# A change to a kernel

A Trainium2 kernel in Tile. Each change is traced through the code before it is run; then its result is given, and at the end why.

## The inputs

From the reference program:

~~~python
D_MODEL = 2048
BATCH = 1
SEQ = 256
DEPTH = 2
MIX_WIDTH = D_MODEL
DN_HEADS = 8
DN_HEAD_DIM = 128
DN_WIDTH = DN_HEADS * DN_HEAD_DIM
DN_CHUNK = 64
SHORT_CONV = 4
POOL_WINDOWS = (2, 4, 8, 16)
POOL_GROUPS = len(POOL_WINDOWS)
POOL_WIDTH = MIX_WIDTH - DN_WIDTH
POOL_GROUP_DIM = POOL_WIDTH // POOL_GROUPS
EVEN_IN = 4 * DN_WIDTH + 2 * DN_HEADS + POOL_WIDTH
CONF_WIDTH = D_MODEL
CONF_WIN = 31
D_FF = 4 * D_MODEL
N_EVEN = (DEPTH + 1) // 2
N_ODD = DEPTH // 2
EPS = 1e-6
kernel_name = 'hybrid_deltanet_pool_conformer_trunk'
_drawn_inputs = setup_inputs
def setup_inputs(seed: int = 0) -> dict:
    key = jax.random.key(seed)
    ks = jax.random.split(key, 24)
    f32 = jnp.float32
    def nrm(k, shape, fan_in):
        return jax.random.normal(k, shape, f32) * fan_in ** -0.5
    def gain(k, shape):
        return 1.0 + 0.05 * jax.random.normal(k, shape, f32)
    dt = jnp.exp(jax.random.uniform(ks[9], (N_EVEN, DN_HEADS), f32, math.log(1e-3), math.log(1e-1)))
    return {
        'x': jax.random.normal(ks[0], (BATCH, SEQ, D_MODEL), f32),
        'norm_mix_pre': gain(ks[1], (DEPTH, D_MODEL)),
        'norm_mix_post': gain(ks[2], (DEPTH, D_MODEL)),
        'norm_mlp_pre': gain(ks[3], (DEPTH, D_MODEL)),
        'norm_mlp_post': gain(ks[4], (DEPTH, D_MODEL)),
        'even_w_in': nrm(ks[5], (N_EVEN, D_MODEL, EVEN_IN), D_MODEL),
        'even_conv': nrm(ks[6], (N_EVEN, SHORT_CONV, 3 * DN_WIDTH), SHORT_CONV),
        'even_a_log': jnp.log(jax.random.uniform(ks[8], (N_EVEN, DN_HEADS), f32, 1.0, 16.0)),
        'even_dt_bias': dt + jnp.log(-jnp.expm1(-dt)),
        'even_dn_norm': gain(ks[10], (N_EVEN, DN_HEAD_DIM)),
        'even_pool_w': nrm(ks[11], (N_EVEN, POOL_GROUPS, POOL_GROUP_DIM, POOL_GROUP_DIM), POOL_GROUP_DIM),
        'even_pool_scale': gain(ks[12], (N_EVEN, POOL_WIDTH)),
        'even_w_out': nrm(ks[13], (N_EVEN, MIX_WIDTH, D_MODEL), MIX_WIDTH),
        'odd_w_in': nrm(ks[14], (N_ODD, D_MODEL, 2 * CONF_WIDTH), D_MODEL),
        'odd_dw': nrm(ks[15], (N_ODD, CONF_WIN, CONF_WIDTH), CONF_WIN),
        'odd_dw_b': 0.02 * jax.random.normal(ks[16], (N_ODD, CONF_WIDTH), f32),
        'odd_ln_g': gain(ks[17], (N_ODD, CONF_WIDTH)),
        'odd_ln_b': 0.02 * jax.random.normal(ks[18], (N_ODD, CONF_WIDTH), f32),
        'odd_w_out': nrm(ks[19], (N_ODD, CONF_WIDTH, D_MODEL), CONF_WIDTH),
        'mlp_w_up': nrm(ks[20], (DEPTH, D_MODEL, D_FF), D_MODEL),
        'mlp_w_down': nrm(ks[21], (DEPTH, D_FF, D_MODEL), D_FF),
    }
def setup_inputs(seed=0):
    import zlib
    import numpy as np
    out = dict(_drawn_inputs(seed))
    spreads = {}
    factors = {'odd_dw_b': 2.668, 'odd_ln_b': 5.446}
    for name, (base, spread) in spreads.items():
        noise = np.random.default_rng([zlib.crc32(name.encode()), seed]).standard_normal(out[name].shape)
        drawn = base * np.exp(spread * noise) if base else spread * noise
        out[name] = __import__('jax').numpy.asarray(drawn.astype(out[name].dtype))
    for name, factor in factors.items():
        out[name] = (out[name] * factor).astype(out[name].dtype)
    return out
~~~

## The kernel

This version passes the check below.

~~~python
from contextlib import ExitStack
import concourse.bass as bass
import concourse.tile as tile
from concourse import mybir
from concourse._compat import with_exitstack
F32 = mybir.dt.float32
F32R = mybir.dt.float32r
AF = mybir.ActivationFunctionType
ALU = mybir.AluOpType
PSUM = bass.MemoryType.PSUM
P = 128
SEQ = 256
D = 2048
KT = D // P
HEADS = 8
EPS = 1e-6
BIG = 1e30
WINDOWS = (2, 4, 8, 16)
LEVELS = (4, 8, 16, 32, 64)
V_MIX_PRE, V_MLP_PRE = 0, 32
V_CONV = 64
V_DNN = V_CONV + 96
V_PSC = V_DNN + 1
V_DW = V_PSC + 8
V_DWB = V_DW + 32 * KT
V_LNG = V_DWB + KT
V_LNB = V_LNG + KT
V_COLS = V_LNB + KT
ALL, HI, LO = slice(0, 2 * SEQ), slice(0, SEQ), slice(SEQ, 2 * SEQ)
PAD = 31
ROW = PAD + SEQ
@with_exitstack
def trunk_kernel(ctx: ExitStack, tc: tile.TileContext, x_in, xT, vec, posts, ab, cst, msk, inv,
                 ew, eba, epw, ewo, ow, owo, mu, md, out):
    nc = tc.nc
    cp = ctx.enter_context(tc.tile_pool(name="cp", bufs=1))
    wp = ctx.enter_context(tc.tile_pool(name="wp", bufs=3))
    sp = ctx.enter_context(tc.tile_pool(name="sp", bufs=2))
    pp = ctx.enter_context(tc.tile_pool(name="pp", bufs=4, space=PSUM))
    dp = ctx.enter_context(tc.tile_pool(name="dp", bufs=2, space=bass.MemoryType.DRAM))
    def operand_b():
        halves = [cp.tile([P, KT // 2, 2 * SEQ], F32R, tag=f"op_b{i}", name=f"op_b{i}") for i in range(2)]
        return lambda k, sl: halves[k // (KT // 2)][:, k % (KT // 2), sl]
    op_a_tile = cp.tile([P, KT, 2 * SEQ], F32R, name="op_a")
    def op_a(k, sl):
        return op_a_tile[:, k, sl]
    vecs = cp.tile([P, V_COLS], F32, name="vecs")
    csts = cp.tile([P, 6, P], F32, name="csts")
    abs_ = cp.tile([P, 16], F32, name="abs_")
    invs = cp.tile([P, 4, 16], F32, name="invs")
    msks = cp.tile([P, 9, P], mybir.dt.uint8, name="msks")
    ident, triu, ones, pos, neg, blk = (csts[:, i, :] for i in range(6))
    mhalf = cp.tile([P, 1], F32, name="mhalf")
    nc.gpsimd.memset(mhalf, -0.5)
    def big(shape, dt=F32):
        return cp.tile(shape, dt, tag="big", name="big")
    def v(col, n=1):
        return vecs[:, col:col + n]
    def sc(shape, tag, dt=F32, bufs=2, pool=sp):
        return pool.tile(shape, dt, tag=tag, name=tag, bufs=bufs)
    def bank(tag):
        return pp.tile([P, 2 * SEQ], F32, tag=tag, name=tag, bufs=4 if tag == "mm" else 2)
    def act(out_, in_, func=AF.Identity, scale=1.0, bias=0.0, **kw):
        return nc.scalar.activation(out_, in_, func, bias=bias, scale=scale, **kw)
    def stt(out_, a, s, b, op0=ALU.mult, op1=ALU.mult):
        return nc.vector.scalar_tensor_tensor(out_, a, s, b, op0=op0, op1=op1)
    def pin(ins):
        return tc.keep_in_program_order(ins)
    def mm(ps, lhsT, rhs, start=True, stop=True):
        nc.tensor.matmul(ps, lhsT, rhs, start=start, stop=stop)
    def pair(ap):
        return ap.rearrange("p (c t) -> p c t", c=2)
    def both(mask):
        return mask.unsqueeze(1).to_broadcast([P, 2, P])
    spare_pool, turn = [None], [0]
    def load(src, pinned=False):
        pool, extra = wp, {}
        turn[0] = (turn[0] + 1) % 4
        if turn[0] == 0 and spare_pool[0] is not None:
            pool, extra = spare_pool[0], {"bufs": 1}
        w = wp.tile([P, D], F32, tag="w", name="w", bufs=2)
        nc.sync.dma_start(w, src)
        wh = pool.tile([P, D], F32R, tag="wh", name="wh", **extra)
        wl = pool.tile([P, D], F32R, tag="wl", name="wl", **extra)
        ins = nc.scalar.copy(wh, w)
        if pinned:
            pin(ins)
        def low(pinned=False):
            ins = nc.vector.tensor_sub(wl, w, wh.bitcast(F32))
            if pinned:
                pin(ins)
            return wh, wl
        return low
    def weights(src):
        return load(src)() if isinstance(src, bass.AP) else src
    def merged(ps, wh, wl, op, n):
        for k in range(n):
            a = wh[:, k * P:(k + 1) * P]
            mm(ps, a, op(k, HI), start=k == 0, stop=False)
            mm(ps, a, op(k, LO), start=False, stop=False)
            mm(ps, wl[:, k * P:(k + 1) * P], op(k, HI), start=False, stop=k == n - 1)
    def gemm(src, op):
        wh, wl = weights(src)
        ps = bank("mm")
        merged(ps[:, :SEQ], wh, wl, op, KT)
        return ps[:, :SEQ]
    def gemm2(src, op):
        wh, wl = weights(src)
        ps = bank("mm")
        for k in range(KT):
            mm(ps, wh[:, k * P:(k + 1) * P], op(k, ALL), start=k == 0, stop=False)
            mm(ps[:, :SEQ], wl[:, k * P:(k + 1) * P], op(k, HI), start=False, stop=k == KT - 1)
        s = sc([P, SEQ], "hl")
        nc.scalar.copy(s, ps[:, SEQ:])
        return ps[:, :SEQ], s
    def gemm_t(srcs, op, order=(0, 1, 2, 3)):
        ps = [bank("mm"), bank("mm")]
        for q in order:
            wh, wl = weights(srcs[q])
            for kk in range(4):
                k = 4 * q + kk
                h, l = wh[:, 512 * kk:512 * kk + 512], wl[:, 512 * kk:512 * kk + 512]
                for c in range(2):
                    xh, xl = (op(k, slice(s + c * P, s + (c + 1) * P)) for s in (0, SEQ))
                    mm(ps[c], xh, h, start=k == 4 * order[0], stop=False)
                    mm(ps[c], xh, l, start=False, stop=False)
                    mm(ps[c], xl, h, start=False, stop=k == 4 * order[-1] + 3)
        return ps
    def split(op, k, src, scale=1.0):
        first = act(op(k, HI), src, scale=scale)
        hi = op(k, HI).bitcast(F32)
        if isinstance(scale, float):
            return first, nc.vector.tensor_sub(op(k, LO), src, hi)
        return first, stt(op(k, LO), src, scale, hi, op1=ALU.subtract)
    def rsqrt(dst, m):
        nc.gpsimd.tensor_tensor(dst, m, mhalf.to_broadcast(m.shape), op=ALU.pow)
        return dst
    def spread(col):
        ps = bank("sm")
        for c in range(2):
            mm(ps[:, c * P:(c + 1) * P], col[:, c:c + 1].to_broadcast([P, P]), ident)
        r = sc([P, SEQ], "rrow")
        nc.scalar.copy(r, ps[:, :SEQ])
        return r
    def channel_sums(acc):
        ps = bank("sm")
        for c in range(2):
            mm(ps[:, c * P:(c + 1) * P], acc[:, c * P:(c + 1) * P], ones)
        return pair(ps[:, :SEQ])[:, :, 0]
    def mean(src, scale, add):
        m = sc([P, 2], "mc", bufs=4)
        nc.vector.tensor_scalar(m, src, scale, add, op0=ALU.mult, op1=ALU.add)
        return m
    def square_into(acc, src, first, pool):
        if first:
            act(acc, src, AF.Square)
        else:
            s = sc([P, SEQ], "sq", pool=pool)
            act(s, src, AF.Square)
            nc.vector.tensor_add(acc, acc, s)
    def gains(i, pool):
        g = pool.tile([P, D], F32, tag="gains", name="gains", bufs=1)
        nc.sync.dma_start(g, posts[i:i + 1, :].to_broadcast([P, D]))
        return g
    def reload(src, pool):
        x = pool.tile([P, 2, D], F32, name="x")
        for c in range(2):
            nc.sync.dma_start(x[:, c, :], src[:, c, :])
        return x
    def post_norm(x, mix, rr, g_next=None, ahead=()):
        def update(lo, hi):
            for c in range(2):
                xs = x[:, c, lo * P:hi * P]
                pin(stt(xs, mix[:, c, lo * P:hi * P], rr[:, c:c + 1], xs, op1=ALU.add))
                if g_next is None:
                    nc.sync.dma_start(out[:, c, lo * P:hi * P], xs)
        def operand(lo, hi):
            for k in range(lo, hi):
                ps = bank(("sm", "ch")[k % 2])
                for c in range(2):
                    nc.tensor.transpose(ps[:, c * P:(c + 1) * P], x[:, c, k * P:(k + 1) * P], ident)
                for ins in split(op_a, k, ps[:, :SEQ], scale=v(g_next + k)):
                    pin(ins)
        if g_next is None:
            for b in range(4):
                update(4 * b, 4 * b + 4)
            return
        parts = ((0, 2), (2, 4), (4, 8), (8, 12), (12, 16))
        ready = [weights(src) for src in ahead[:-1]]
        last = load(ahead[-1], pinned=True)
        update(*parts[0])
        for i, part in enumerate(parts):
            if i + 1 < len(parts):
                update(*parts[i + 1])
            operand(*part)
            if i == 1:
                ready.append(last(pinned=True))
        return ready
    def rms(ss):
        s = sc([P, 2], "mc", bufs=4)
        pin(nc.vector.tensor_reduce(s, ss, axis=mybir.AxisListType.X, op=ALU.add))
        m = sc([P, 2], "mc", bufs=4)
        pin(nc.vector.tensor_scalar(m, s, 1.0 / D, EPS, op0=ALU.mult, op1=ALU.add))
        return rsqrt(sc([P, 2], "rc"), m)
    def mean_square(x, junk):
        ss = sc([P, 2], "mc", bufs=4)
        for c in range(2):
            pin(act(junk[:, c, :], x[:, c, :], AF.Square, accum_out=ss[:, c:c + 1]))
        return mean(ss, 1.0 / D, EPS)
    def project_out(src, op_b, g, order):
        mix = big([P, 2, D])
        ss = sc([P, 2, 4], "ss8")
        for b in range(4):
            ps = gemm_t(src[b], op_b, order)
            for c in range(2):
                j = sc([P, 512], "j5")
                act(j, ps[c], AF.Square, accum_out=ss[:, c, b:b + 1])
            for c in range(2):
                if b == 3 and c == 1:
                    rr = rms(ss)
                ins = nc.vector.tensor_mul(mix[:, c, 512 * b:512 * b + 512], ps[c], g[:, 512 * b:512 * b + 512])
                if b == 3:
                    pin(ins)
        return mix, rr
    def mlp(layer, r2, g, ready):
        mix = big([P, 2, D])
        ss = sc([P, 2, 4], "ss8")
        for piece in range(4):
            op_b = operand_b()
            for n in range(KT):
                hh, s = gemm2(ready.pop(0) if ready else mu[layer, piece * KT + n], op_a)
                h = sc([P, SEQ], "h")
                nc.vector.tensor_add(h, hh, s)
                f = sc([P, SEQ], "f")
                stt(f, h, 0.0, h, op0=ALU.max)
                split(op_b, n, f)
            for b in range(4):
                ps = gemm_t(md[layer, piece, b], op_b)
                for c in range(2):
                    m = mix[:, c, 512 * b:512 * b + 512]
                    if piece == 0:
                        nc.scalar.copy(m, ps[c])
                        continue
                    nc.vector.tensor_add(m, ps[c], m)
                    if piece == 3:
                        j = sc([P, 512], "j5")
                        act(j, m, AF.Square, scale=r2[:, c:c + 1], accum_out=ss[:, c, b:b + 1])
                if piece == 3:
                    for c in range(2):
                        m = mix[:, c, 512 * b:512 * b + 512]
                        if b == 3 and c == 1:
                            rr = rms(ss)
                        ins = stt(m, m, r2[:, c:c + 1], g[:, 512 * b:512 * b + 512])
                        if b == 3:
                            pin(ins)
        return mix, rr
    def first_operand(ep):
        acc = sc([P, SEQ], "acc", pool=ep, bufs=1)
        xqs = []
        for i in range(4):
            xq = sc([P, 4, SEQ], "xq", pool=ep, bufs=4)
            nc.sync.dma_start(xq, xT[:, 4 * i:4 * i + 4, :])
            xqs.append(xq)
        for k in range(KT):
            split(op_a, k, xqs[k // 4][:, k % 4, :], scale=v(V_MIX_PRE + k))
        for k in range(KT):
            square_into(acc, xqs[k // 4][:, k % 4, :], k == 0, ep)
        mraw = ep.tile([P, 9, P], F32, name="mraw", bufs=1)
        nc.gpsimd.dma_start(mraw, msk)
        nc.gpsimd.tensor_copy(msks, mraw)
        return spread(rsqrt(sc([P, 2], "rc"), mean(channel_sums(acc), 1.0 / D, EPS)))
    def gate_weights():
        w = wp.tile([P, D], F32, tag="w", name="w", bufs=2)
        nc.sync.dma_start(w[:, :KT * 16], eba)
        wv = w[:, :KT * 16].rearrange("p (k m) -> p k m", m=16)
        wh = wp.tile([P, D], F32R, tag="wh", name="wh")
        wl = wp.tile([P, D], F32R, tag="wl", name="wl")
        nc.vector.memset(wh.bitcast(F32), 0.0)
        nc.gpsimd.memset(wl.bitcast(F32), 0.0)
        whv = wh.rearrange("p (k m) -> p k m", m=P)[:, :, :16]
        nc.scalar.copy(whv, wv)
        nc.vector.tensor_sub(wl.rearrange("p (k m) -> p k m", m=P)[:, :, :16], wv, whv.bitcast(F32))
        return wh, wl
    def gates(r, wh, wl, ep):
        ps = bank("mm")
        merged(ps[:, :SEQ], wh, wl, op_a, KT)
        row = sc([16, SEQ], "t1", pool=ep)
        nc.vector.tensor_mul(row, ps[:16, :SEQ], r[:16, :])
        pt = bank("sm")
        for c in range(2):
            nc.tensor.transpose(pt[:, 16 * c:16 * c + 16], row[:, c * P:(c + 1) * P], ident[:16, :16])
        bt = sc([P, 2, 16], "bt", pool=ep, bufs=1)
        nc.vector.tensor_copy(bt, pt[:, :32].rearrange("p (c j) -> p c j", c=2))
        def small(tag):
            return sc([P, 2, HEADS], tag, pool=ep, bufs=1)
        al = sc([P, HEADS], "al", pool=ep, bufs=1)
        act(al, abs_[:, :HEADS], AF.Exp)
        beta, nbeta, g = small("beta"), small("nbeta"), small("g")
        act(beta, bt[:, :, :HEADS], AF.Exp, scale=-1.0)
        nc.vector.tensor_scalar_add(beta, beta, 1.0)
        nc.vector.reciprocal(beta, beta)
        nc.vector.tensor_scalar_mul(nbeta, beta, -1.0)
        a, e, z, z2, q = small("ga"), small("ge"), small("gz"), small("gz2"), small("gq")
        nc.vector.tensor_add(a, bt[:, :, HEADS:], abs_[:, HEADS:].unsqueeze(1).to_broadcast([P, 2, HEADS]))
        stt(e, a, -1.0, a, op1=ALU.max)
        act(e, e, AF.Exp, scale=-1.0)
        nc.vector.tensor_scalar_add(z, e, 2.0)
        nc.vector.reciprocal(z, z)
        nc.vector.tensor_mul(z, z, e)
        nc.vector.tensor_mul(z2, z, z)
        nc.vector.tensor_scalar_mul(q, z2, 1.0 / 17.0)
        for n in (15, 13, 11, 9, 7, 5, 3):
            stt(q, q, 1.0 / n, z2, op0=ALU.add)
        stt(q, q, 1.0, z, op0=ALU.add)
        nc.vector.tensor_scalar_max(a, a, 0.0)
        stt(a, q, 2.0, a, op1=ALU.add)
        stt(g, a, -1.0, al.unsqueeze(1).to_broadcast([P, 2, HEADS]))
        gf = g.rearrange("p c h -> p (c h)")
        ps = bank("sm")
        mm(ps[:, :16], triu, gf)
        mm(ps[:, 16:32], ones, gf)
        gc, ngc, eg, ek, be = small("gc"), small("ngc"), small("eg"), small("ek"), small("be")
        gcv = ps[:, :16].rearrange("p (c h) -> p c h", c=2)
        nc.vector.tensor_copy(gc, gcv)
        nc.vector.tensor_scalar_mul(ngc, gcv, -1.0)
        nc.vector.tensor_add(ek, ps[:, 16:32].rearrange("p (c h) -> p c h", c=2), ngc)
        act(eg, gc, AF.Exp)
        act(ek, ek, AF.Exp)
        nc.vector.tensor_mul(be, beta, eg)
        em = big([P, 2, HEADS, 2, P])
        for h in range(HEADS):
            ps = bank("sm")
            for c in range(2):
                mm(ps[:, c * P:(c + 1) * P], g[:, c, h:h + 1].to_broadcast([P, P]), triu)
            for i, mask in enumerate((pos, neg)):
                t = sc([P, 2, P], "t2", pool=ep, bufs=3)
                nc.vector.tensor_add(t, pair(ps[:, :SEQ]), both(mask))
                for c in range(2):
                    if i == 0:
                        act(em[:, 0, h, c, :], t[:, c, :], AF.Exp, scale=-1.0, bias=gc[:, c, h:h + 1])
                    else:
                        act(em[:, 1, h, c, :], t[:, c, :], AF.Exp, bias=ngc[:, c, h:h + 1])
        return em, beta, nbeta, eg, ek, be
    def conv4(n, r, ep):
        ps = gemm(ew[n], op_a)
        s = sc([P, SEQ], "t1", pool=ep)
        nc.vector.tensor_mul(s, ps, r)
        a = sc([P, SEQ], "t2", pool=ep, bufs=3)
        act(a, s, scale=v(V_CONV + 4 * n + 3))
        for d in (1, 2, 3):
            stt(a[:, d:], s[:, :SEQ - d], v(V_CONV + 4 * n + 3 - d), a[:, d:], op1=ALU.add)
        o = sc([P, SEQ], "kvq", pool=ep, bufs=6)
        act(o, a, AF.Silu)
        return o
    def flip(src):
        ps = bank("sm")
        for c in range(2):
            s = src[:, c, :] if len(src.shape) == 3 else src[:, c * P:(c + 1) * P]
            nc.tensor.transpose(ps[:, c * P:(c + 1) * P], s, ident)
        return pair(ps[:, :SEQ])
    def sumsq(src, ep, scale=None):
        ss = sc([P, 2], "ss")
        for c in range(2):
            j = sc([P, P], "jj", pool=ep, bufs=1)
            act(j, src[:, c, :], AF.Square, scale=1.0 if scale is None else scale[:, c:c + 1],
                accum_out=ss[:, c:c + 1])
        return ss
    def heads(h0, r, ep, scr, obs, em, beta, nbeta, eg, ek, be):
        def t3(tag, bufs=2):
            return sc([P, 2, P], tag, pool=ep, bufs=bufs)
        def t2(tag, bufs=1):
            return sc([P, P], tag, pool=ep, bufs=bufs)
        def quad(ap):
            return ap.rearrange("p (i t) -> p i t", i=4)
        def all4(mask):
            return mask.unsqueeze(1).to_broadcast([P, 4, P])
        kns, knTs = [], []
        a, aT, b, t = (scr[:, i] for i in range(4))
        spare = [scr[:, 6], scr[:, 7]]
        def keys():
            for h in (h0, h0 + 1):
                kT = conv4(HEADS + h, r, ep)
                kt = flip(kT)
                rk = rsqrt(sc([P, 2], "rk"), mean(sumsq(kt, ep), 1.0, EPS))
                kn, knT = t3("kn", 4), t3("knT", 4)
                for c in range(2):
                    act(kn[:, c, :], kt[:, c, :], scale=rk[:, c:c + 1])
                nc.scalar.copy(knT, flip(kn))
                kns.append(kn)
                knTs.append(knT)
        fronts = []
        def front():
            for hh in range(2):
                h, kn, knT = h0 + hh, kns[hh], knTs[hh]
                vt = flip(conv4(2 * HEADS + h, r, ep))
                vb = t3("vb", 4)
                for c in range(2):
                    act(vb[:, c, :], vt[:, c, :], scale=beta[:, c, h:h + 1])
                qT = conv4(h, r, ep)
                rq = rsqrt(sc([P, 2], "rq", bufs=4), mean(sumsq(flip(qT), ep), float(P), EPS * P))
                ps = bank("sm")
                at = t3("at", 4)
                for c in range(2):
                    mm(ps[:, c * P:(c + 1) * P], knT[:, c, :], qT[:, c * P:(c + 1) * P])
                nc.vector.tensor_mul(at, pair(ps[:, :SEQ]), em[:, 1, h, :, :])
                zp = gemm(ew[3 * HEADS + h], op_a)
                zs = sc([P, SEQ], "zs", pool=ep, bufs=4)
                nc.vector.tensor_mul(zs, zp, r)
                act(zs, zs, AF.Silu)
                fronts.append((vb, qT, rq, at, zs))
        def inverse(tT):
            ps = bank("ch")
            for i in range(4):
                knT = knTs[i // 2][:, i % 2, :]
                mm(ps[:, i * P:(i + 1) * P], knT, knT)
            for i in range(4):
                h, c = h0 + i // 2, i % 2
                stt(a[:, i, :], ps[:, i * P:(i + 1) * P], nbeta[:, c, h:h + 1], em[:, 0, h, c, :])
            ps = bank("ch")
            for i in range(4):
                nc.tensor.transpose(ps[:, i * P:(i + 1) * P], a[:, i, :], ident)
            nc.scalar.copy(aT, quad(ps))
            bT, xs = spare
            nc.vector.tensor_mul(b, a, all4(blk))
            nc.vector.tensor_mul(bT, aT, all4(blk))
            nc.vector.tensor_add(t, b, all4(ident))
            nc.vector.tensor_add(tT, bT, all4(ident))
            ps = bank("ch")
            for i in range(4):
                mm(ps[:, i * P:(i + 1) * P], b[:, i, :], bT[:, i, :])
            nc.scalar.copy(xs, quad(ps))
            pq, pr = bank("ch"), bank("ch")
            for i in range(4):
                mm(pq[:, i * P:(i + 1) * P], xs[:, i, :], t[:, i, :])
            for i in range(4):
                mm(pr[:, i * P:(i + 1) * P], t[:, i, :], xs[:, i, :])
            nc.vector.tensor_add(t, t, quad(pq))
            nc.vector.tensor_add(tT, tT, quad(pr))
            for lv in range(len(LEVELS)):
                last = lv == len(LEVELS) - 1
                px = bank("ch")
                xs = spare[lv % 2]
                for i in range(4):
                    mm(px[:, i * P:(i + 1) * P], aT[:, i, :], t[:, i, :])
                nc.scalar.copy(xs, quad(px))
                if not last:
                    pq = bank("ch")
                    for i in range(4):
                        mm(pq[:, i * P:(i + 1) * P], tT[:, i, :], xs[:, i, :])
                    nc.vector.copy_predicated(t, all4(msks[:, lv, :]), quad(pq))
                pr = bank("ch")
                for i in range(4):
                    mm(pr[:, i * P:(i + 1) * P], xs[:, i, :], tT[:, i, :])
                nc.vector.copy_predicated(tT, all4(msks[:, 4 + lv, :]), quad(pr))
        def finish(tT):
            for hh in range(2):
                h, kn = h0 + hh, kns[hh]
                vb, qT, rq, at, zs = fronts[hh]
                i0, i1 = 2 * hh, 2 * hh + 1
                kd, kb = t2("kd"), t2("kb")
                act(kd, kn[:, 0, :], scale=ek[:, 0, h:h + 1])
                act(kb, kn[:, 1, :], scale=be[:, 1, h:h + 1])
                vn, st, nw = t3("vn"), t2("st", 2), t2("nw", 2)
                ps = bank("sm")
                mm(ps[:, :P], tT[:, i0, :], vb[:, 0, :])
                mm(ps[:, P:2 * P], kb, tT[:, i1, :])
                nc.scalar.copy(vn[:, 0, :], ps[:, :P])
                act(nw, ps[:, P:2 * P], scale=-1.0)
                ps = bank("sm")
                mm(ps[:, :P], kd, vn[:, 0, :])
                nc.scalar.copy(st, ps[:, :P])
                ps = bank("sm")
                mm(ps[:, :P], tT[:, i1, :], vb[:, 1, :], stop=False)
                mm(ps[:, :P], nw, st, start=False)
                nc.scalar.copy(vn[:, 1, :], ps[:, :P])
                o = t3("o")
                ps = bank("sm")
                mm(ps[:, :P], at[:, 0, :], vn[:, 0, :])
                mm(ps[:, P:2 * P], qT[:, P:], st)
                mm(ps[:, 2 * P:3 * P], at[:, 1, :], vn[:, 1, :])
                nc.scalar.copy(o[:, 0, :], ps[:, :P])
                act(o[:, 1, :], ps[:, P:2 * P], scale=eg[:, 1, h:h + 1])
                nc.vector.tensor_add(o[:, 1, :], ps[:, 2 * P:3 * P], o[:, 1, :])
                ss = sumsq(o, ep, scale=rq)
                ro = rsqrt(sc([P, 2], "ro"), mean(ss, 1.0 / P, EPS))
                nc.vector.tensor_mul(ro, ro, rq)
                for c in range(2):
                    act(o[:, c, :], o[:, c, :], scale=ro[:, c:c + 1])
                oT = flip(o)
                y = sc([P, SEQ], "y", pool=ep)
                stt(pair(y), oT, v(V_DNN), pair(zs))
                split(obs, h, y)
        return keys, front, inverse, finish
    def pooling(r, ep, op_b):
        wh, wl = weights(epw)
        pool = big([P, 2 * len(WINDOWS), 2 * SEQ], F32R)
        for g, win in enumerate(WINDOWS):
            pl = lambda k, sl, g=g: pool[:, 2 * g + k, sl]
            for j in range(2):
                ps = gemm(ew[4 * HEADS + 2 * g + j], op_a)
                b = sc([P, 16 + SEQ], "t1", pool=ep)
                nc.gpsimd.memset(b[:, :16], 0.0)
                nc.vector.tensor_mul(b[:, 16:], ps, r)
                cur, d = b, 1
                while d < win:
                    nxt = sc([P, 16 + SEQ], "t2", pool=ep, bufs=3)
                    lo = 2 * d - 1
                    nc.vector.tensor_add(nxt[:, lo:], cur[:, lo:], cur[:, lo - d:16 + SEQ - d])
                    cur, d = nxt, 2 * d
                m = sc([P, SEQ], "zs", pool=ep, bufs=4)
                nc.vector.tensor_mul(m[:, :16], cur[:, 16:32], invs[:, g, :])
                nc.vector.tensor_sub(m[:, :16], m[:, :16], b[:, 16:32])
                stt(m[:, 16:], cur[:, 32:], 1.0 / win, b[:, 32:], op1=ALU.subtract)
                split(pl, j, m)
            for j in range(2):
                ps = bank("mm")
                a = [w[:, 512 * g:512 * g + 512].rearrange("p (k j m) -> p k j m", k=2, j=2)[:, :, j, :]
                     for w in (wh, wl)]
                for k in range(2):
                    mm(ps[:, :SEQ], a[0][:, k, :], pl(k, HI), start=k == 0, stop=False)
                    mm(ps[:, :SEQ], a[0][:, k, :], pl(k, LO), start=False, stop=False)
                    mm(ps[:, :SEQ], a[1][:, k, :], pl(k, HI), start=False, stop=k == 1)
                split(op_b, HEADS + 2 * g + j, ps[:, :SEQ], scale=v(V_PSC + 2 * g + j))
    def even():
        with tc.tile_pool(name="fp", bufs=2) as fp:
            wh, wl = gate_weights()
            r = first_operand(fp)
        with tc.tile_pool(name="ep", bufs=2) as ep:
            gs = gates(r, wh, wl, ep)
            scr = cp.tile([P, 8, 4, P], F32, tag="op_b1", name="scr")
            lower = cp.tile([P, KT // 2, 2 * SEQ], F32R, tag="op_b0", name="op_b0")
            rounds = [heads(h, r, ep, scr, lambda k, sl: lower[:, k, sl], *gs) for h in range(0, HEADS, 2)]
            rounds[0][0]()
            for i, (_, front, inverse, finish) in enumerate(rounds):
                front()
                if i + 1 < len(rounds):
                    rounds[i + 1][0]()
                with tc.high_priority():
                    inverse(scr[:, 4 + i % 2])
                    finish(scr[:, 4 + i % 2])
            upper = cp.tile([P, KT // 2, 2 * SEQ], F32R, tag="op_b1", name="op_b1")
            def op_b(k, sl):
                return (lower if k < KT // 2 else upper)[:, k % (KT // 2), sl]
            pooling(r, ep, op_b)
        return op_b
    def odd(r, ready):
        with tc.tile_pool(name="op", bufs=2) as op:
            ys = big([P, KT, SEQ])
            acs, acq = sc([P, SEQ], "acs", pool=op, bufs=1), sc([P, SEQ], "acq", pool=op, bufs=1)
            ky, sq = sc([P, SEQ], "ky", pool=op, bufs=1), sc([P, SEQ], "sq15", pool=op, bufs=1)
            warm = sc([P, 1], "warm", pool=op, bufs=1)
            taps = v(V_DW, 32 * KT).rearrange("p (n i) -> p n i", n=KT)
            def gated(n):
                ps = gemm(ready.pop(0) if ready else ow[KT + n], op_a)
                sg = sc([P, SEQ], "sg", pool=op)
                nc.vector.tensor_mul(sg, ps, r)
                act(sg, sg, AF.Sigmoid)
                nc.vector.tensor_mul(sg, sg, r)
                ps = gemm(ready.pop(0) if ready else ow[n], op_a)
                u = sc([P, ROW], "u", pool=op)
                nc.gpsimd.memset(u[:, :PAD], 0.0)
                nc.vector.tensor_mul(u[:, PAD:], ps, sg)
                ud = dp.tile([P, ROW], F32, tag="ud", name="ud")
                nc.sync.dma_start(ud, u)
                us = sc([P, 4, ROW], "us", pool=op, bufs=3)
                nc.sync.dma_start(us.rearrange("p g t -> p (g t)")[:, :4 * ROW - 3],
                                    bass.AP(tensor=ud.tensor, offset=ud.offset,
                                            ap=[[1, 4], [4 * ROW, 32], [1, 4 * ROW - 3]]))
                return us
            def convolved(n, us):
                wd = sc([P, 32, 32], "wd", pool=op)
                nc.vector.tensor_mul(wd, taps[:, n, :].unsqueeze(2).to_broadcast([P, 32, 32]),
                                     dia.unsqueeze(1).to_broadcast([P, 32, 32]))
                ps = bank("sm")
                for i in range(8):
                    for g in range(4):
                        nc.tensor.matmul(ps[32 * g:32 * g + 32, :SEQ], wd[:, 8 * g + i, :],
                                         us[:, g, PAD - 3 - 4 * i:PAD - 3 - 4 * i + SEQ],
                                         start=i == 0, stop=i == 7, tile_position=(0, 32 * g))
                a = ys[:, n, :]
                bias = v(V_DWB + n)
                if n == 0:
                    act(a, ps[:, :SEQ], bias=bias)
                    pk = bank("sm")
                    mm(pk[:, :SEQ], ones, a)
                    act(ky, pk[:, :SEQ], scale=1.0 / P)
                    nc.vector.tensor_sub(a, a, ky)
                    nc.vector.tensor_copy(acs, a)
                    act(acq, a, AF.Square)
                    return
                stt(a, ps[:, :SEQ], bias, ky, op0=ALU.add, op1=ALU.subtract)
                s = sq if n == KT - 1 else sc([P, SEQ], "sq", pool=op)
                act(s, a, AF.Square)
                if n < KT - 1:
                    nc.vector.tensor_add(acs, acs, a)
                    nc.vector.tensor_add(acq, acq, s)
            def totals(acc, last):
                ps = bank("ch")
                for c in range(2):
                    t = slice(c * P, (c + 1) * P)
                    mm(ps[:, t], acc[:, t], ones, stop=False)
                    mm(ps[:, t], last[:, t], ones, start=False)
                return pair(ps[:, :SEQ])[:, :, 0]
            lag = []
            for n in range(KT):
                lag.append((n, gated(n)))
                if len(lag) == 3:
                    convolved(*lag.pop(0))
            pin(act(warm, mhalf, AF.Silu))
            while lag:
                convolved(*lag.pop(0))
            last = ys[:, KT - 1, :]
            mc, vc = sc([P, 2], "mc", bufs=4), sc([P, 2], "mc", bufs=4)
            pin(nc.vector.tensor_scalar(mc, totals(acs, last), 1.0 / D, 0.0, op0=ALU.mult, op1=ALU.add))
            pin(nc.vector.tensor_scalar(vc, totals(acq, sq), 1.0 / D, EPS, op0=ALU.mult, op1=ALU.add))
            m2 = sc([P, 2], "rk")
            pin(nc.vector.tensor_mul(m2, mc, mc))
            pin(nc.vector.tensor_sub(vc, vc, m2))
            rc = rsqrt(sc([P, 2], "rc"), vc)
            mr = sc([P, 2], "rk")
            pin(nc.vector.tensor_mul(mr, mc, rc))
            rows = bank("sm")
            for i, col in enumerate((rc, mr)):
                for c in range(2):
                    mm(rows[:, i * SEQ + c * P:i * SEQ + (c + 1) * P], col[:, c:c + 1].to_broadcast([P, P]), ident)
            op_b = operand_b()
            def scaled(n):
                a = ys[:, n, :]
                pin(nc.vector.tensor_mul(a, a, rows[:, :SEQ]))
                pin(nc.vector.tensor_sub(a, a, rows[:, SEQ:]))
                pin(act(a, a, AF.Silu, scale=v(V_LNG + n), bias=v(V_LNB + n)))
            scaled(0)
            for n in range(KT):
                if n + 1 < KT:
                    scaled(n + 1)
                for ins in split(op_b, n, ys[:, n, :]):
                    pin(ins)
        return op_b
    nc.gpsimd.dma_start(vecs, vec)
    nc.gpsimd.dma_start(csts, cst)
    nc.gpsimd.dma_start(abs_, ab)
    nc.gpsimd.dma_start(invs, inv)
    dia = cp.tile([P, 32], F32, name="dia")
    nc.vector.tensor_add(dia, ident[:, :32], ident[:, 32:64])
    nc.vector.tensor_add(dia, dia, ident[:, 64:96])
    nc.vector.tensor_add(dia, dia, ident[:, 96:])
    xd = dp.tile([P, 2, D], F32, name="xd", bufs=1)
    r = ready = None
    for layer in range(2):
        if layer == 0:
            op_b = even()
        else:
            op_b = odd(r, ready)
        with tc.tile_pool(name="xp", bufs=1) as xp:
            spare_pool[0], turn[0] = xp, 0
            g = gains(2 * layer, xp)
            x = reload(x_in if layer == 0 else xd, xp)
            mix, rr = project_out(ewo if layer == 0 else owo, op_b, g, (2, 3, 0, 1) if layer == 0 else (0, 1, 2, 3))
            ready = post_norm(x, mix, rr, V_MLP_PRE + KT * layer, [mu[layer, n] for n in range(4)])
            r2 = mean_square(x, mix)
            nc.vector.reciprocal(r2, r2)
            g = gains(2 * layer + 1, xp)
            mix, rr = mlp(layer, r2, g, ready)
            if layer == 0:
                ready = post_norm(x, mix, rr, V_MIX_PRE + KT, [ow[KT], ow[0], ow[KT + 1]])
                r = spread(rsqrt(sc([P, 2], "rc"), mean_square(x, mix)))
                nc.gpsimd.dma_start(xd, x)
            else:
                post_norm(x, mix, rr)
            spare_pool[0] = None
def kernel(**inputs):
    import numpy as np
    import concourse.bacc as bacc
    from concourse.bass_utils import run_bass_kernel_spmd
    a = {k: np.asarray(val) for k, val in inputs.items()}
    def tiled(w):
        k, n = w.shape
        return w.reshape(k // P, P, n // P, P).transpose(2, 1, 0, 3).reshape(n // P, P, k)
    def col(w):
        return w.reshape(-1, P).T
    dw = np.concatenate([a["odd_dw"][0][::-1], np.zeros((1, D), np.float32)])
    dw = dw.reshape(8, 4, KT, 4, 32)[:, ::-1].transpose(1, 4, 2, 3, 0).reshape(P, KT * 32)
    vec = np.concatenate(
        [col(a["norm_mix_pre"]), col(a["norm_mlp_pre"]),
         a["even_conv"][0].reshape(4, 24, P).transpose(2, 1, 0).reshape(P, 96),
         a["even_dn_norm"][0][:, None], col(a["even_pool_scale"][0]), dw,
         col(a["odd_dw_b"][0]), col(a["odd_ln_g"][0]), col(a["odd_ln_b"][0])], axis=1)
    posts = np.stack([a[n][i] for i in range(2) for n in ("norm_mix_post", "norm_mlp_post")])
    ab = np.broadcast_to(np.concatenate([a["even_a_log"][0], a["even_dt_bias"][0]]), (P, 16))
    i, j = np.arange(P)[:, None], np.arange(P)[None, :]
    cst = np.stack([i == j, i <= j, np.ones((P, P)), BIG * (i <= j), -BIG * (j < i), i // 4 == j // 4],
                   axis=1).astype(np.float32)
    low = [(i // (2 * s) == j // (2 * s)) & (i % (2 * s) >= s) & (j % (2 * s) < s) for s in LEVELS]
    msk = np.stack(low[:4] + [m.T for m in low], axis=1).astype(np.float32)
    inv = np.stack([1.0 / np.minimum(np.arange(1, 17), w) for w in WINDOWS]).astype(np.float32)
    inv = np.broadcast_to(inv, (P, 4, 16))
    w_in = a["even_w_in"][0]
    eba = w_in[:, 4096:4112].reshape(KT, P, 16).transpose(1, 0, 2).reshape(P, KT * 16)
    w_in = np.concatenate([w_in[:, :4096], w_in[:, 4112:]], axis=1)
    epw = a["even_pool_w"][0].reshape(4, 2, P, 256).transpose(2, 0, 1, 3).reshape(P, D)
    w_odd = a["odd_w_in"][0].reshape(D, 2 * KT, 4, 32).transpose(0, 1, 3, 2).reshape(D, 2 * D)
    def blocks(w):
        return w.reshape(4, 4, P, 4, 512).transpose(3, 0, 2, 1, 4).reshape(4, 4, P, D)
    x = a["x"][0]
    arrays = {
        "x_in": x.reshape(2, P, D).transpose(1, 0, 2),
        "xT": x.T.reshape(KT, P, SEQ).transpose(1, 0, 2),
        "vec": vec, "posts": posts, "ab": ab, "cst": cst, "msk": msk, "inv": inv,
        "ew": tiled(w_in), "eba": eba, "epw": epw, "ewo": blocks(a["even_w_out"][0]),
        "ow": tiled(w_odd), "owo": blocks(a["odd_w_out"][0]),
        "mu": np.stack([tiled(w) for w in a["mlp_w_up"]]),
        "md": np.stack([np.stack([blocks(w[p * D:(p + 1) * D]) for p in range(4)]) for w in a["mlp_w_down"]]),
    }
    arrays = {k: np.ascontiguousarray(val) for k, val in arrays.items()}
    nc = bacc.Bacc("TRN2", target_bir_lowering=False, num_devices=1)
    args = [nc.dram_tensor(k, val.shape, mybir.dt.from_np(val.dtype), kind="ExternalInput").ap()
            for k, val in arrays.items()]
    args.append(nc.dram_tensor("out_0_dram", (P, 2, D), F32, kind="ExternalOutput").ap())
    with tile.TileContext(nc, schedule_with_timeline_sim=True) as tc:
        trunk_kernel(tc, *args)
    r = run_bass_kernel_spmd(nc, [arrays], core_ids=[0])
    got = r.results[0]["out_0_dram"]
    return np.ascontiguousarray(got.transpose(1, 0, 2)).reshape(1, SEQ, D)
~~~

## The check

Each version is built for the chip and then run in the instruction-level simulator with its race detector on. The run must end, and the outputs must be finite and agree with the reference within bounds. A version can fail by a data race, a semaphore race, a deadlock, NaN or inf, wrong values, a read of memory that it has not written, or a refusal by the build. The simulator fills memory that was never written with NaN and refuses most reads of bytes that still belong to an earlier tile. Tile gives a tile its slot at its first write; tiles of one tag take their slots in the order in which the code first writes them, while other ready work may be reordered; a deadlock over slots is found when the kernel is built.

## Change 1, to the kernel above

~~~diff
--- before.py
+++ after.py
@@ -17,18 +17,21 @@
 BIG = 1e30
 WINDOWS = (2, 4, 8, 16)
 LEVELS = (4, 8, 16, 32, 64)
+NEAR, GROUPS = 11, 5
 V_MIX_PRE, V_MLP_PRE = 0, 32
 V_CONV = 64
 V_DNN = V_CONV + 96
 V_PSC = V_DNN + 1
 V_DW = V_PSC + 8
-V_DWB = V_DW + 32 * KT
+V_NEAR = V_DW + 4 * GROUPS * KT
+V_DWB = V_NEAR + NEAR * KT
 V_LNG = V_DWB + KT
 V_LNB = V_LNG + KT
 V_COLS = V_LNB + KT
 ALL, HI, LO = slice(0, 2 * SEQ), slice(0, SEQ), slice(SEQ, 2 * SEQ)
 PAD = 31
 ROW = PAD + SEQ
+FAR = ROW - 3 - NEAR
 @with_exitstack
 def trunk_kernel(ctx: ExitStack, tc: tile.TileContext, x_in, xT, vec, posts, ab, cst, msk, inv,
                  ew, eba, epw, ewo, ow, owo, mu, md, out):
@@ -549,7 +552,7 @@
             acs, acq = sc([P, SEQ], "acs", pool=op, bufs=1), sc([P, SEQ], "acq", pool=op, bufs=1)
             ky, sq = sc([P, SEQ], "ky", pool=op, bufs=1), sc([P, SEQ], "sq15", pool=op, bufs=1)
             warm = sc([P, 1], "warm", pool=op, bufs=1)
-            taps = v(V_DW, 32 * KT).rearrange("p (n i) -> p n i", n=KT)
+            taps = v(V_DW, 4 * GROUPS * KT).rearrange("p (n i) -> p n i", n=KT)
             def gated(n):
                 ps = gemm(ready.pop(0) if ready else ow[KT + n], op_a)
                 sg = sc([P, SEQ], "sg", pool=op)
@@ -557,30 +560,40 @@
                 act(sg, sg, AF.Sigmoid)
                 nc.vector.tensor_mul(sg, sg, r)
                 ps = gemm(ready.pop(0) if ready else ow[n], op_a)
-                u = sc([P, ROW], "u", pool=op)
+                u = sc([P, ROW], "u", pool=op, bufs=4)
                 nc.gpsimd.memset(u[:, :PAD], 0.0)
                 nc.vector.tensor_mul(u[:, PAD:], ps, sg)
                 ud = dp.tile([P, ROW], F32, tag="ud", name="ud")
                 nc.sync.dma_start(ud, u)
                 us = sc([P, 4, ROW], "us", pool=op, bufs=3)
-                nc.sync.dma_start(us.rearrange("p g t -> p (g t)")[:, :4 * ROW - 3],
-                                    bass.AP(tensor=ud.tensor, offset=ud.offset,
-                                            ap=[[1, 4], [4 * ROW, 32], [1, 4 * ROW - 3]]))
-                return us
-            def convolved(n, us):
-                wd = sc([P, 32, 32], "wd", pool=op)
-                nc.vector.tensor_mul(wd, taps[:, n, :].unsqueeze(2).to_broadcast([P, 32, 32]),
-                                     dia.unsqueeze(1).to_broadcast([P, 32, 32]))
+                for g in range(4):
+                    nc.sync.dma_start(us[:, g, :FAR],
+                                      bass.AP(tensor=ud.tensor, offset=ud.offset + 32 * g * ROW,
+                                              ap=[[1, 4], [ROW, 32], [1, FAR]]))
+                return u, us
+            def convolved(n, u, us):
+                w = v(V_NEAR + n * NEAR, NEAR)
+                near = sc([P, SEQ], "near", pool=op, bufs=2)
+                if n == 0:
+                    act(near, u[:, PAD:], scale=w[:, :1])
+                else:
+                    stt(near, u[:, PAD:], w[:, :1], ky, op1=ALU.subtract)
+                for d in range(1, NEAR):
+                    stt(near, u[:, PAD - d:PAD - d + SEQ], w[:, d:d + 1], near, op1=ALU.add)
+                wd = sc([P, 4 * GROUPS, 32], "wd", pool=op)
+                nc.vector.tensor_mul(wd, taps[:, n, :].unsqueeze(2).to_broadcast([P, 4 * GROUPS, 32]),
+                                     dia.unsqueeze(1).to_broadcast([P, 4 * GROUPS, 32]))
                 ps = bank("sm")
-                for i in range(8):
+                for i in range(GROUPS):
+                    lo = PAD - 3 - NEAR - 4 * i
                     for g in range(4):
-                        nc.tensor.matmul(ps[32 * g:32 * g + 32, :SEQ], wd[:, 8 * g + i, :],
-                                         us[:, g, PAD - 3 - 4 * i:PAD - 3 - 4 * i + SEQ],
-                                         start=i == 0, stop=i == 7, tile_position=(0, 32 * g))
+                        nc.tensor.matmul(ps[32 * g:32 * g + 32, :SEQ], wd[:, GROUPS * g + i, :],
+                                         us[:, g, lo:lo + SEQ],
+                                         start=i == 0, stop=i == GROUPS - 1, tile_position=(0, 32 * g))
                 a = ys[:, n, :]
                 bias = v(V_DWB + n)
                 if n == 0:
-                    act(a, ps[:, :SEQ], bias=bias)
+                    stt(a, ps[:, :SEQ], bias, near, op0=ALU.add, op1=ALU.add)
                     pk = bank("sm")
                     mm(pk[:, :SEQ], ones, a)
                     act(ky, pk[:, :SEQ], scale=1.0 / P)
@@ -588,7 +601,7 @@
                     nc.vector.tensor_copy(acs, a)
                     act(acq, a, AF.Square)
                     return
-                stt(a, ps[:, :SEQ], bias, ky, op0=ALU.add, op1=ALU.subtract)
+                stt(a, ps[:, :SEQ], bias, near, op0=ALU.add, op1=ALU.add)
                 s = sq if n == KT - 1 else sc([P, SEQ], "sq", pool=op)
                 act(s, a, AF.Square)
                 if n < KT - 1:
@@ -603,7 +616,7 @@
                 return pair(ps[:, :SEQ])[:, :, 0]
             lag = []
             for n in range(KT):
-                lag.append((n, gated(n)))
+                lag.append((n, *gated(n)))
                 if len(lag) == 3:
                     convolved(*lag.pop(0))
             pin(act(warm, mhalf, AF.Silu))
@@ -678,12 +691,13 @@
         return w.reshape(k // P, P, n // P, P).transpose(2, 1, 0, 3).reshape(n // P, P, k)
     def col(w):
         return w.reshape(-1, P).T
-    dw = np.concatenate([a["odd_dw"][0][::-1], np.zeros((1, D), np.float32)])
-    dw = dw.reshape(8, 4, KT, 4, 32)[:, ::-1].transpose(1, 4, 2, 3, 0).reshape(P, KT * 32)
+    dw = a["odd_dw"][0][::-1]
+    near = dw[:NEAR].reshape(NEAR, KT, P).transpose(2, 1, 0).reshape(P, KT * NEAR)
+    dw = dw[NEAR:].reshape(GROUPS, 4, KT, 4, 32)[:, ::-1].transpose(1, 4, 2, 3, 0).reshape(P, KT * 4 * GROUPS)
     vec = np.concatenate(
         [col(a["norm_mix_pre"]), col(a["norm_mlp_pre"]),
          a["even_conv"][0].reshape(4, 24, P).transpose(2, 1, 0).reshape(P, 96),
-         a["even_dn_norm"][0][:, None], col(a["even_pool_scale"][0]), dw,
+         a["even_dn_norm"][0][:, None], col(a["even_pool_scale"][0]), dw, near,
          col(a["odd_dw_b"][0]), col(a["odd_ln_g"][0]), col(a["odd_ln_b"][0])], axis=1)
     posts = np.stack([a[n][i] for i in range(2) for n in ("norm_mix_post", "norm_mlp_post")])
     ab = np.broadcast_to(np.concatenate([a["even_a_log"][0], a["even_dt_bias"][0]]), (P, 16))
@@ -698,7 +712,6 @@
     eba = w_in[:, 4096:4112].reshape(KT, P, 16).transpose(1, 0, 2).reshape(P, KT * 16)
     w_in = np.concatenate([w_in[:, :4096], w_in[:, 4112:]], axis=1)
     epw = a["even_pool_w"][0].reshape(4, 2, P, 256).transpose(2, 0, 1, 3).reshape(P, D)
-    w_odd = a["odd_w_in"][0].reshape(D, 2 * KT, 4, 32).transpose(0, 1, 3, 2).reshape(D, 2 * D)
     def blocks(w):
         return w.reshape(4, 4, P, 4, 512).transpose(3, 0, 2, 1, 4).reshape(4, 4, P, D)
     x = a["x"][0]
@@ -707,7 +720,7 @@
         "xT": x.T.reshape(KT, P, SEQ).transpose(1, 0, 2),
         "vec": vec, "posts": posts, "ab": ab, "cst": cst, "msk": msk, "inv": inv,
         "ew": tiled(w_in), "eba": eba, "epw": epw, "ewo": blocks(a["even_w_out"][0]),
-        "ow": tiled(w_odd), "owo": blocks(a["odd_w_out"][0]),
+        "ow": tiled(a["odd_w_in"][0]), "owo": blocks(a["odd_w_out"][0]),
         "mu": np.stack([tiled(w) for w in a["mlp_w_up"]]),
         "md": np.stack([np.stack([blocks(w[p * D:(p + 1) * D]) for p in range(4)]) for w in a["mlp_w_down"]]),
     }
~~~

### Trace

1. The diff, hunk by hunk.
 - Constants: `NEAR, GROUPS = 11, 5`; `V_DW` now spans 320 columns, a new `V_NEAR` spans 176, and `FAR = ROW - 3 - NEAR`.
 - `taps` becomes 20 columns per channel tile.
 - `gated`: tag `u` gets 4 slots; one DMA into `us` becomes four, each filling `us[:, g, :FAR]`; `u` is returned too.
 - `convolved`: new tile `near` (2 slots), 11 vector/scalar instructions, `wd` of 20 blocks, 5 matmul groups into an "sm" bank, and an `stt` that adds `near`.
 - `lag` holds triples.
 - Host: `near` and `dw` are cut from the taps, `near` joins `vec`, and the channel permutation `w_odd` goes.

2. Column layout of `vec`. `V_DW` = 64+96+1+8 = 169. `V_NEAR` = 169+4*5*16 = 489, `V_DWB` = 489+11*16 = 665, and `V_COLS` = 713. The host concatenates 32+32+96+1+8+320+176+16+16+16 = 713 columns, with `dw, near` in that order before `col(a["odd_dw_b"][0])`. Every offset meets its data, and `nc.gpsimd.dma_start(vecs, vec)` keeps matching shapes.

3. Is the permutation removed consistently? Before, partition 4j+g of `u` held channel 32g+j, and one DMA from `offset` with step `4 * ROW` took rows 4j..4j+3. Now partition c holds channel c. The DMA for g starts at `32 * g * ROW` and walks `[[1, 4], [ROW, 32], [1, FAR]]`, so destination partition 32s+j receives `ud[32g+j][s+t]`. That is channel 32g+j shifted by s, the same meaning as before. Gate and value both come from the unpermuted `tiled(a["odd_w_in"][0])`, and `r` is the same on every partition. The matmul puts channel 32g+m on output partition 32g+m, because `dia` is one where p%32 equals m, so `ys`, bias, `V_LNG` and `owo` keep natural order. Consistent.

4. Far taps. After reversal, `dw[d]` weights lag d. `dw[NEAR:]` has 31-11 = 20 rows and reshapes to (5,4,16,4,32). With the second axis flipped, entry (i,s) is lag 11+4i+3-s. The transpose gives partition 32s+j and column n*20+5g+i, matching `taps[:, n, :]` and `wd[:, GROUPS * g + i, :]`. The matmul reads from `lo = PAD - 3 - NEAR - 4 * i`: 17 for i=0, 9 for i=2, 1 for i=4. Element t comes from `u[lo+s+t]`, lag 31-lo-s = 14+4i-s. These agree; at i=0, s=3 the lag is 11, and at i=4, s=0 it is 30. Lags 11 to 30 each appear once.

5. Do these reads leave written bytes? `FAR` = 287-14 = 273. The largest read is [17, 273), ending exactly at `FAR`; the smallest starts at 1. The unwritten tail `us[:, g, 273:]` is never read. On the source side the last element is s+FAR-1 = 3+272 = 275 within a 287-element row, and the last row is 32*3+31 = 127. In bounds.

6. Near taps. `near` on the host is `dw[:11]` as (11,16,128) transposed to (128,16,11), so column n*11+d is lag d of tile n. `w = v(V_NEAR + n * NEAR, NEAR)` picks it. The loop reads `u[:, PAD - d:PAD - d + SEQ]`: d=1 from 30, d=5 from 26, d=10 from 21 to 277. The memset fills columns 0 to 30 and the multiply fills 31 to 286, so all is written. Lags 0 to 10 join 11 to 30 without gap or repeat.

7. The mean shift. For n=0, `act(near, u[:, PAD:], scale=w[:, :1])` has no `ky`, and `ky` is then subtracted from `a`, as before. For n=1 to 15 the first `stt` forms u*w0-ky, and the last forms (ps+bias)+near. `ky` is written in trip 0 before trip 1 reads it. The sum equals the old ps+bias-ky up to fp32 rounding.

8. Are the new operands legal? Each `stt` on `near` takes two SBUF tensors starting at partition 0, so the different-quadrant hang described in the Trainium skill's "VectorE: DVE Perf Modes" page does not arise. The last takes one PSUM tensor and one SBUF tensor, within the one-PSUM-input limit of the "PSUM — Partial Sum Buffer" page. The scalar columns are fp32 [P,1]. In-place `near` coincides exactly with its input, with no shift. The matmul groups write quadrants 0 to 3 of one bank, each starting at i=0 and stopping at i=4, so a `start` on one quadrant clears no other quadrant.

9. Slots. At trip 2 `lag` holds 0, 1 and 2, then `convolved(0)` runs before `gated(3)`. So at most three `u` and three `us` are pending against 4 and 3 slots; the write of `us` for trip 3 follows reads coded earlier. `near` of trip 2 needs the slot of trip 0, whose last reader is the `stt` of trip 0. After trip 15 the remaining 14 and 15 drain. Could the "sm" banks close a circle? At n=0 `ps` and `pk` take two banks; `ps` is released by an `stt` that waits on its matmuls and `near`, which depends on `u` and `vecs`. No circle.

10. Are the `ud` accesses ordered? Four reads of trip n instead of one must follow the write of trip n. Each read names `ud.tensor` in its AP with an offset in that tile, and Tile records every accessor for dependencies and release. The four destination ranges of `us` are disjoint, and the matmuls reading each g depend on its DMA. Issue order alone would not suffice, but waits are generated from accesses.

11. Space: `u` adds about 2304 bytes, `near` 2048, `wd` saves 3072 and `vecs` saves 64, a net growth near 1.2 KiB. The odd pool comes to about 33 KiB, while `xp`, opened at the same level after it closes, takes 8192+16384+16384 = 40960 bytes and already fits. Room closes.

12. Weighed together, tap indices, channel order, bounds and lifetimes all close. The riskiest new access is the four-part load into `us`; `us[:, g, lo:lo+SEQ]` ending at 273 = `FAR`, with base `ud.offset + 32 * g * ROW`, closes it. The forecast is a pass.

Verdict before the run: it passes the check (chance of passing: 90 in 100).

### Result

The version passed the check.

## Why change 1 passed

A near version read memory that it had not written, or went out of bounds:

~~~text
RuntimeError: Attempt to read data for sbuf tensor ky_10012 (id: 1204) accessed memory that's potentially conflicting with
  - gains_4874 (line 165, id: 602)
~~~

From that version to this one:

~~~diff
--- before.py
+++ after.py
@@ -561,5 +561,5 @@
                 nc.vector.tensor_mul(sg, sg, r)
                 ps = gemm(ready.pop(0) if ready else ow[n], op_a)
-                u = sc([P, ROW], "u", pool=op)
+                u = sc([P, ROW], "u", pool=op, bufs=4)
                 nc.gpsimd.memset(u[:, :PAD], 0.0)
                 nc.vector.tensor_mul(u[:, PAD:], ps, sg)
@@ -571,14 +571,14 @@
                                       bass.AP(tensor=ud.tensor, offset=ud.offset + 32 * g * ROW,
                                               ap=[[1, 4], [ROW, 32], [1, FAR]]))
+                return u, us
+            def convolved(n, u, us):
                 w = v(V_NEAR + n * NEAR, NEAR)
-                acc = sc([P, SEQ], "near", pool=op, bufs=4)
+                near = sc([P, SEQ], "near", pool=op, bufs=2)
                 if n == 0:
-                    act(acc, u[:, PAD:], scale=w[:, :1])
+                    act(near, u[:, PAD:], scale=w[:, :1])
                 else:
-                    stt(acc, u[:, PAD:], w[:, :1], ky, op1=ALU.subtract)
+                    stt(near, u[:, PAD:], w[:, :1], ky, op1=ALU.subtract)
                 for d in range(1, NEAR):
-                    stt(acc, u[:, PAD - d:PAD - d + SEQ], w[:, d:d + 1], acc, op1=ALU.add)
-                return us, acc
-            def convolved(n, us, near):
+                    stt(near, u[:, PAD - d:PAD - d + SEQ], w[:, d:d + 1], near, op1=ALU.add)
                 wd = sc([P, 4 * GROUPS, 32], "wd", pool=op)
                 nc.vector.tensor_mul(wd, taps[:, n, :].unsqueeze(2).to_broadcast([P, 4 * GROUPS, 32]),
~~~

The weak point is the lifetime of `ky`. It is written once, by `act(ky, pk[:, :SEQ], scale=1.0 / P)` inside `convolved(0)`. The loop runs `gated(0)`, `gated(1)` and `gated(2)` before `convolved(0)`, because `if len(lag) == 3:` delays it.

The near version built the near-tap sum at the end of `gated`, so `stt(acc, u[:, PAD:], w[:, :1], ky, op1=ALU.subtract)` for n=1 and n=2 stood in the code before any write of `ky`. Its message reports a read of `ky`: `ky_10012` conflicts with `gains_4874`. `gains` belongs to the pool `xp`, closed before `odd` opens its own pool, so the bytes still counted as `gains` when read. That the failing instruction is the `stt` of n=1 is likely; the message does not name it.

Here the sum stands in `convolved`, after `def convolved(n, u, us):`. The calls pop in order 0, 1, 2, and n=0 takes the branch without `ky`. Every `ky` read is therefore coded after its write, and Tile orders the two. The deciding rule, that a read must follow a write of that tile, comes from the check's statement and the message.

The trace in hindsight. The forecast was right. Step 7 decided it: `ky` is produced in `convolved(0)`, subtracted from `a` there after its write, and read by the near-tap sum only from `convolved(1)` on. Step 9 supplies the order behind this, three `gated` calls and then `convolved(0)`. Step 12 ranks the `us` load as riskiest, while the near version broke on `ky`, which step 7 had closed in one sentence.

Recounted: 713 columns, reads of `us` within [1, 273), source end 275 below 287, lags 11 to 30, 1216 bytes of growth and 40960 bytes for `xp` all hold. The pass settles the space, slot and `ud` ordering doubts for the build and simulator; a run on a chip is not run.

To carry over. When work moves between the producing and the lagged half of a software-pipelined loop, list every value that the lagged half writes once, and check by hand for the first trips that each reader is coded after that write.
